# A change to a kernel

A Trainium2 kernel in Tile. Each change is traced through the code before it is run; then its result is given, and at the end why.

## The inputs

From the reference program:

~~~python
D_MODEL = 2048
BATCH = 1
SEQ = 512
DEPTH = 1
CHUNK = 64
PLE_DIM = 256
EPS = 1e-6
A_HEADS = 8
A_HEAD_DIM = 128
A_WIDTH = A_HEADS * A_HEAD_DIM
IDX_HEADS = 16
IDX_DIM = 64
TOPK_MAX = 256
R_HEADS = 8
R_KEY_DIM = 128
R_VAL_DIM = 128
R_WIDTH = R_HEADS * R_VAL_DIM
ROPE_BASE = 10000.0
N_BUCKETS = 32
MAX_DISTANCE = 128
SPLITS = (A_WIDTH, A_WIDTH, A_WIDTH, A_WIDTH,
          IDX_HEADS * IDX_DIM, IDX_DIM, IDX_HEADS,
          R_HEADS * R_KEY_DIM, R_HEADS * R_KEY_DIM,
          R_WIDTH, R_WIDTH,
          D_MODEL, D_MODEL)
IN_WIDTH = int(sum(SPLITS))
SPLIT_POINTS = tuple(int(s) for s in np.cumsum(SPLITS)[:-1])
kernel_name = 'hybrid_dsa_retention_gated_block'
_drawn_inputs = setup_inputs
def setup_inputs(seed: int = 0) -> dict:
    key = jax.random.key(seed)
    ks = jax.random.split(key, 14)
    f32 = jnp.float32
    x = jax.random.normal(ks[0], (BATCH, SEQ, D_MODEL), f32)
    p = jax.random.normal(ks[1], (DEPTH, BATCH, SEQ, PLE_DIM), f32)
    offsets = jax.random.randint(ks[2], (BATCH, 1), 0, 64) * CHUNK
    positions = (offsets + jnp.arange(SEQ)[None, :]).astype(jnp.int32)
    w_in = jax.random.normal(ks[3], (DEPTH, D_MODEL, IN_WIDTH), f32) * D_MODEL ** -0.5
    norm_gain = 1.0 + 0.02 * jax.random.normal(ks[4], (DEPTH, D_MODEL), f32)
    w_a_out = jax.random.normal(ks[5], (DEPTH, A_WIDTH, D_MODEL), f32) * A_WIDTH ** -0.5
    w_b_out = jax.random.normal(ks[6], (DEPTH, R_WIDTH, D_MODEL), f32) * R_WIDTH ** -0.5
    w_o = jax.random.normal(ks[7], (DEPTH, D_MODEL, D_MODEL), f32) * D_MODEL ** -0.5
    ret_gn_gain = 1.0 + 0.02 * jax.random.normal(ks[8], (DEPTH, R_WIDTH), f32)
    w_ple = jax.random.normal(ks[9], (DEPTH, PLE_DIM, D_MODEL), f32) * PLE_DIM ** -0.5
    w_ple_gate = jax.random.normal(ks[10], (DEPTH, D_MODEL, D_MODEL), f32) * D_MODEL ** -0.5
    rel_bias = 0.5 * jax.random.normal(ks[11], (N_BUCKETS, A_HEADS), f32)
    final_gain = 1.0 + 0.02 * jax.random.normal(ks[12], (D_MODEL,), f32)
    return {'x': x, 'p': p, 'positions': positions, 'w_in': w_in, 'norm_gain': norm_gain,
            'w_a_out': w_a_out, 'w_b_out': w_b_out, 'w_o': w_o, 'ret_gn_gain': ret_gn_gain,
            'w_ple': w_ple, 'w_ple_gate': w_ple_gate, 'rel_bias': rel_bias,
            'final_gain': final_gain}
def setup_inputs(seed=0):
    import zlib
    import numpy as np
    out = dict(_drawn_inputs(seed))
    spreads = {}
    factors = {'norm_gain': 4.383, 'ret_gn_gain': 8.0, 'rel_bias': 3.247, 'final_gain': 2.908}
    for name, (base, spread) in spreads.items():
        noise = np.random.default_rng([zlib.crc32(name.encode()), seed]).standard_normal(out[name].shape)
        drawn = base * np.exp(spread * noise) if base else spread * noise
        out[name] = __import__('jax').numpy.asarray(drawn.astype(out[name].dtype))
    for name, factor in factors.items():
        out[name] = (out[name] * factor).astype(out[name].dtype)
    return out
~~~

## The kernel

This version passes the check below. Parts that the changes do not touch are left out, as marked.

~~~python
import collections
import contextlib
import heapq
import math
import concourse.bass as bass
import concourse.tile as tile
from concourse import mybir
F32 = mybir.dt.float32
F32R = mybir.dt.float32r
BF = mybir.dt.bfloat16
I32 = mybir.dt.int32
AF = mybir.ActivationFunctionType
OP = mybir.AluOpType
L = 512
# ... lines 15 to 19 left out
NEG = -1e30
TOFF = [0, 128, 384, 768]
# ... lines 22 to 29 left out
def block_kernel(tc, xT, pT, posb, posq, w_in, w_v, w_ik, w_a, w_b, w_o, w_ple, w_gate,
                 w_gt, w_pt, fgb, tab, gains, cst, dec, out, out_a, out_b):
    nc = tc.nc
    pe, dve, act, pool, sp = nc.tensor, nc.vector, nc.scalar, nc.gpsimd, nc.sync
    with contextlib.ExitStack() as ctx:
        cp = ctx.enter_context(tc.tile_pool(name="consts", bufs=1))
        up = ctx.enter_context(tc.tile_pool(name="slots", bufs=U_BUFS))
        bp = ctx.enter_context(tc.tile_pool(name="big", bufs=BIG_BUFS))
        wp = ctx.enter_context(tc.tile_pool(name="weights", bufs=W_BUFS))
        sm = ctx.enter_context(tc.tile_pool(name="small", bufs=8))
        pp = ctx.enter_context(tc.tile_pool(name="psum", bufs=8, space=bass.MemoryType.PSUM))
        dp = ctx.enter_context(tc.tile_pool(name="dram", bufs=1, space=bass.MemoryType.DRAM))
        if MANUAL:
            ctx.enter_context(tc.manual_schedule())
        def U(name, dt=F32):
            return up.tile([128, L], dt, name=name, tag="u")
        def B(name, dt=F32):
            return bp.tile([128, 1280], dt, name=name, tag="b")
        def P(name):
            return pp.tile([128, L], F32, name=name, tag="p")
# ... lines 50 to 58 left out
        state = {"raw": 0, "split": 0, "rate": BG_RATE}
        in_raws = set()
        def raw(src, k0, nk, cols, plus=None):
            raws.append((src, k0, nk, cols, plus))
            return len(raws) - 1
        def block(src, chunks, cols=128):
            ids, k0 = [], 0
            for nk in chunks:
                ids.append(len(units))
                units.append((raw(src, k0, nk, cols), None, nk, cols))
                k0 += nk
            return ids
        def block_pair(s1, s2):
            b11, b12, b21, b22 = (s1, 0), (s2, 0), (s1, 8), (s2, 8)
            first = len(units)
            t = raw(*b12, 8, 128, b22)
            w11, w21, w22 = (raw(*b, 8, 128) for b in (b11, b21, b22))
            for r, plus in ((t, b11), (w11, b12), (w21, None), (w22, None), (t, w21), (t, None), (w11, None)):
                units.append((r, plus, 8, 128))
            return list(range(first, first + 7))
        def view(t, nk, cols):
            return t.rearrange("p a c -> p (a c)")[:, 0:nk * cols].rearrange("p (a c) -> p a c", c=cols)
        def add_block(r, b):
            src, k0 = b
            pool.dma_start(out=raw_tiles[r], in_=src[:, k0:k0 + 8, :], accum_op=OP.add)
        def load_to(n):
            need = max((u[0] for u in units[:n]), default=-1) + 1
            while state["raw"] < need:
                i = state["raw"]
                src, k0, nk, cols, plus = raws[i]
                if nk * cols <= L and i < 4:
                    t = U("wraw4").rearrange("p (a c) -> p a c", c=128)
                else:
                    t = wp.tile([128, 8, 128], F32, name="wraw", tag="wraw", bufs=RAW_BUFS)
                sp.dma_start(view(t, nk, cols), src[:, k0:k0 + nk, :])
                raw_tiles[i] = t
                if plus is not None:
                    add_block(i, plus)
                state["raw"] += 1
        def split_to(n):
            while state["split"] < min(n, len(units)):
                i = state["split"]
# ... lines 101 to 105 left out
                if i in in_raws:
                    t = wp.tile([128, 2, 512], F32R, name="whl", tag="wraw", bufs=RAW_BUFS)
                    h, l = t[:, 0:1], t[:, 1:2]
                elif nk * cols == L:
                    h, l = (U(n, F32R).rearrange("p (a c) -> p a c", c=cols) for n in ("wh4", "wl4"))
                else:
                    h, l = (view(wp.tile([128, 8, 128], F32R, name=n, tag=n), nk, cols) for n in ("wh", "wl"))
                act.activation(h, raw, AF.Copy)
                def rest(r=r, plus=plus, l=l, raw=raw, h=h):
                    if unfinished.pop(r, None) is None:
# ... lines 116 to 119 left out
                    elif plus is not None:
                        add_block(r, plus)
                unfinished[r] = rest
                later(1, rest)
                loaded[i] = (h, l)
                state["split"] += 1
        todo = collections.deque()
# ... lines 127 to 129 left out
        def later(n, f):
            if n <= 0:
                return f()
            tick[1] += 1
            heapq.heappush(soon, (tick[0] + n, tick[1], f))
        def step():
# ... lines 136 to 138 left out
            f = todo.popleft() if todo else None
            if f is not None:
# ... lines 141 to 143 left out
        def drain():
            while todo or soon:
                step()
        def ksteps(ids):
            return [(i, k) for i in ids for k in range(units[i][2])]
        def gemms(jobs, ahead=None, order=None, each=None):
            pss = [P(j[4]) for j in jobs]
            seqs = [ksteps(j[0]) for j in jobs]
            late = order is not None
            order = order or range(len(seqs[0]))
            for s in order:
                for ps, seq, (_, w, parts, c, _) in zip(pss, seqs, jobs):
                    i, k = seq[s]
                    if k == 0:
                        split_to(i + (ahead or AHEAD) - (late and s > 0))
# ... lines 159 to 162 left out
                    pe.matmul(o, h[:, k, w], a, start=(s == order[0]), stop=False)
                    pe.matmul(o, h[:, k, w], b, start=False, stop=False)
                    pe.matmul(o, l[:, k, w], a, start=False, stop=(s == order[-1]))
                    step()
                if each is not None:
                    each(s)
            return pss
        ALL = slice(0, L)
        def gemm(ids, parts, name, c=ALL, order=None):
# ... lines 172 to 182 stand in the diff
                f(t, x, y)
                done(t[:, LO], t[:, HI], i, c)
            def last():
                copy("e3", p)
                out(dve.tensor_sub, p, E["pv"], 1, HI)
                out(dve.tensor_add, r, E["e3"], 1, LO)
            after = {
                0: lambda: copy("pv", v),
                1: lambda: copy("e1", p),
                2: lambda: out(dve.tensor_sub, q, E["e1"], 0, LO),
                4: lambda: copy("e2", p),
                5: lambda: out(dve.tensor_sub, v, E["e2"], 0, HI),
                6: last,
            }
            banks = (v, p, q, r, p, v, p)
            runs = [(n, range(8), True) for n in range(7)]
            if late:
                runs[0:2] = [(n, range(7), False) for n in (0, 1)] + [(n, (7,), True) for n in (0, 1)]
            count = 0
            for n, ks, end in runs:
                i, o = ids[n], banks[n]
                if ks[0] == 0:
                    split_to(i + AHEAD - (late and n == 1))
                    load_to(i + AHEAD + LOADS)
                parts = (1, 0) if n in (4, 6) else (0, 1)
                for part in parts:
                    w, c = loaded[i][part], (ALL, LO)[part]
                    for k in ks:
                        pe.matmul(o[:, c], w[:, k], X[PRODUCTS[n]][k][:, c], start=(n < 4 and part == 0 and k == 0),
                                  stop=(part == parts[1] and k == 7), skip_group_check=True)
                        count += 1
                        if count % 2 == 0:
# ... lines 215 to 220 stand in the diff
            def parts(n, k, src, sign=1.0):
                t = U(name + n, F32R)
                act.activation(t[:, LO], src, AF.Copy, scale=sign)
                if sign > 0:
# ... lines 225 to 234 stand in the diff
                dve.tensor_sub(t2[:, LO], x[:, LO], x[:, HI])
                dve.tensor_sub(t1[:, LO], x[:, HI], y[:, HI])
                dve.tensor_sub(t1[:, HI], x[:, LO], t1[:, LO])
                dve.tensor_sub(t2[:, HI], y[:, LO], t1[:, HI])
            def one(k, i):
                if i == 0:
                    parts("a11", k, lo(k)[:, LO], -1.0)
                    parts("a12", k, hi(k)[:, LO])
                elif i == 1:
                    sums(k)
                    parts("s3", k, T[k][1][:, LO])
                elif i == 2:
                    parts("s1", k, T[k][0][:, LO])
                    parts("s2", k, T[k][0][:, HI])
                else:
                    parts("s4", k, T.pop(k)[1][:, HI])
                    parts("a22", k, hi(k)[:, HI])
            return X, one
        X_STEPS = 4
        K8 = (8, 8)
        col = lambda g, m: w_in[g + m]
        AQ, AK, AZ, IQ, RQ, RK, RZ, GA, GB = 0, 8, 16, 24, 32, 40, 48, 56, 72
        u_ik = block(w_ik, (2, 2, 4, 4, 4), 208)
        u_iq = [None] + [block(col(IQ, m), K8) for m in range(1, 8)]
        u_rv, u_av = ([block(w_v[i], (2,) * 8, 512) for i in g] for g in ((0, 1), (2, 3)))
        u_r, u_g = [], []
        for h in range(NH):
            u_r.append(block_pair(col(RQ, h), col(RK, h)))
            for n in (2 * h, 2 * h + 1):
                g, m = ((GB, 2 * n), (GA, 2 * n - 16))[n >= 8]
                u_g.append(block_pair(col(g, m), col(g, m + 1)))
        u_rz = [block_pair(col(RZ, m), col(RZ, m + 1)) for m in range(0, NH, 2)]
        u_qk = [block_pair(col(AQ, h), col(AK, h)) for h in range(NH)]
        u_az = [block_pair(col(AZ, h), col(AZ, h + 1)) for h in range(0, NH, 2)]
        u_wb = [block(w_b[m], (8,)) for m in range(16)]
        PAIRED = [m + 8 * i for m in range(8) for i in range(2)]
# ... lines 271 to 277 stand in the diff
        sp.dma_start(g_sb, gains)
        ng, fg, gn = g_sb[:, 0:16], g_sb[:, 16:32], g_sb[:, 32:40]
        xs = []
        for k in range(KT):
            if k in (1, 2, 4, 8, 12):
                load_to(state["raw"] + 1)
            if k < 10:
                t = U("xk")
                sp.dma_start(t, xT[:, k, :])
                xs.append(t)
            elif k % 2 == 0:
                t = B("xk2")
                sp.dma_start(t[:, 0:1024].rearrange("p (a c) -> p a c", a=2), xT[:, k:k + 2, :])
                xs += [t[:, 0:512], t[:, 512:1024]]
        cs = cp.tile([128, 130], F32, name="cs")
        ident, invf, halfpi = cs[:, 0:128], cs[:, 128:129], cs[:, 129:130]
# ... lines 294 to 300 stand in the diff
        hparts = []
        acc = [None, None]
        def rms_acc(src, k, c=ALL):
            sq = U("sq")
            act.activation(sq[:, c], src, AF.Square)
            i = k % 2
            if acc[i] is None:
                acc[i] = sq
            else:
                (pool, dve)[i].tensor_add(acc[i][:, c], acc[i][:, c], sq[:, c])
        warm = U("warm", BF)
        dve.memset(warm, 0.0)
        wact = cp.tile([128, 16], F32, name="wact")
        act.activation(wact, mhalf, AF.Copy)
        ps_w = P("ps_warm")
        for i in range(WARM):
            pe.matmul(ps_w, warm[:, 0:128], warm, start=(i == 0), stop=(i == WARM - 1))
        def x_split(k):
            h = U("hh", F32R)
            l = U("hl", F32R)
            act.activation(h, xs[k], AF.Copy, scale=ng[:, k:k + 1])
            dve.scalar_tensor_tensor(l, xs[k], ng[:, k:k + 1], h.bitcast(F32), op0=OP.mult, op1=OP.subtract)
            hparts.append((h, l))
        def rstd_nat(name, ts=range(NT)):
            ps = P("ps_ms")
            for t in ts:
                pe.matmul(ps[:, t:t + 1], acc[0][:, tok(t)], ones[:, 0:1], start=True, stop=True)
            r = cp.tile([128, NT], F32, name=name)
# ... lines 329 to 332 left out
        def bcast(r, name, ts=range(NT)):
# ... lines 334 to 338 left out
            act.activation(o[:, c], ps[:, c], AF.Copy)
# ... lines 340 to 346 left out
        sp.dma_start(cs, cst)
        sp.dma_start(pos_i, posb)
        sp.dma_start(posq_i, posq)
        sp.dma_start(tb, tab)
        for k in range(2, KT):
            todo.append(lambda k=k: x_split(k))
            if k in (4, 5):
                todo.append(None)
            if k == 11:
                todo.extend([None] * 5)
        for k in range(KT):
            todo.extend([lambda k=k: rms_acc(xs[k], k), None])
        ps_ikw, ps_iq0 = gemms([(u_ik, slice(0, 80), hparts, ALL, "ps_ikw"),
                                (u_ik, slice(80, 208), hparts, slice(128, L), "ps_iq")], 2)
        def iq_split(ps):
            ta = U("ta", F32R)
            tz = U("tz", F32R)
            act.activation(ta[0:64, 128:], ps[0:64, 128:], AF.Copy)
            act.activation(tz[64:128, 128:], ps[64:128, 128:], AF.Copy)
# ... lines 366 to 368 left out
        R = {}
        kraw = U("kraw")
        act.activation(kraw[:80, :], ps_ikw[:80, :], AF.Copy)
        ix = iq_split(ps_iq0)
        def f_sum():
            dve.tensor_add(acc[0], acc[0], acc[1])
        def f_rnat():
            R["nat"] = rstd_nat("r_nat")
            acc[0] = acc[1] = None
            r2w = cp.tile([128, NT], F32, name="r2w")
            dve.tensor_mul(r2w, R["nat"], R["nat"])
            dve.tensor_scalar(r2w, r2w, 2.0 ** -5, None, op0=OP.mult)
            R["r2w"] = r2w
        wq = cp.tile([128, NT, 16], F32, name="wq")
        def f_keys1():
# ... lines 384 to 389 left out
            for t in range(NT):
                c = slice(128 * t, 128 * t + 64)
                dve.tensor_scalar(kn[:, c], ps[:, c], R["nat"][:, t:t + 1], None, op0=OP.mult)
                dve.tensor_scalar(wq[:, t, :], ps[:, 128 * t + 64:128 * t + 80], R["r2w"][:, t:t + 1], None,
# ... lines 394 to 399 left out
            R["k"] = kn, kmv, krs
        def f_keys2():
            kn, kmv, krs = R["k"]
# ... lines 403 to 408 left out
            R["kd"] = kd
        def f_keys3():
            ps = P("ps_kT")
            for t in range(NT):
                pe.transpose(ps[:, tok(t)], R["kd"][:, tok(t)], ident)
            ikh = U("ikh", F32R)
            ikl = U("ikl", F32R)
            act.activation(ikh, ps, AF.Copy)
            dve.tensor_sub(ikl, ps, ikh.bitcast(F32))
            R["ik"] = ikh, ikl
        relf = U("relf")
        thr = cp.tile([128, 128], F32, name="thr")
        d3 = cp.tile([128, 3, 32], BF, name="d3")
        def f_bcast():
            R["b"] = bcast(R["nat"], "r_b")[0]
        def f_pos():
            rel_i = U("rel_i", I32)
            pool.tensor_tensor(rel_i, pos_i, pos_i[:, 0:1].to_broadcast([128, L]), op=OP.subtract)
# ... lines 427 to 430 left out
            dl = cp.tile([128, 32], F32, name="dl")
# ... lines 432 to 436 left out
        def f_rope1():
# ... lines 438 to 443 left out
            R["ang"], R["kk"] = ang, kk
        def f_turns(i):
            ang = R["ang"]
            for c in (PI_A, PI_B, PI_C, PI_D)[2 * i:2 * i + 2]:
                dve.scalar_tensor_tensor(ang, R["kk"], -c, ang, op0=OP.mult, op1=OP.add)
            if i:
                dve.tensor_scalar(ang, ang, PI_CLAMP, -PI_CLAMP, op0=OP.min, op1=OP.max)
        def f_rope2():
            ang = R["ang"]
# ... lines 453 to 456 left out
            act.activation(ct, ang, AF.Sin, scale=-1.0, bias=halfpi)
            dve.tensor_scalar(st[0:64, :], st[0:64, :], -1.0, None, op0=OP.mult)
            R["ct"], R["st"] = ct, st
        N3 = [None] * 3
        todo.extend(N3 * 3 + [f_sum] + N3 * 3 + [f_rnat] + N3 * 3 + [f_bcast, None, f_keys1] + N3 * 3 + [f_keys2] + N3 * 2 + [f_keys3] + N3 * 2)
        later(80, f_pos)
        later(96, f_rope1)
        later(104, lambda: f_turns(0))
        later(112, lambda: f_turns(1))
        later(120, f_rope2)
        def index_score(n, lhsT, t):
            ikh, ikl = R["ik"]
# ... lines 469 to 473 left out
            rl = U("relu")
            act.activation(rl[:, :ln], ps[:, :ln], AF.Relu)
            if n == 0 and t == 1:
                R["isc"] = B("isc")
            a = R["isc"][:, IOFF[t]:IOFF[t] + ln]
            if n == 0:
                dve.tensor_scalar(a, rl[:, :ln], wq[:, t, n:n + 1], None, op0=OP.mult)
            else:
                dve.scalar_tensor_tensor(a, rl[:, :ln], wq[:, t, n:n + 1], a, op0=OP.mult, op1=OP.add)
        def index_tile(m, ix):
            todo.extend(N3)
            for s in range(2):
                for t in range(1, NT):
                    todo.append(lambda s=s, t=t: index_score(2 * m + s, ix[s], t))
        index_tile(0, ix)
# ... lines 489 to 496 stand in the diff
            dve.memset(mneg[:, 0:128], 0.0)
            dve.memset(mneg[0:64, 64:128], NEG)
        todo.append(f_masks)
        state["rate"] = BG_RATES[0]
        def topk_round(t, last):
            a = R["isc"][:, IOFF[t]:IOFF[t] + 128 * (t + 1)]
            m8 = S("m8", 8)
# ... lines 504 to 516 stand in the diff
            t, gs = b
            ln = 128 * (t + 1)
            if i == 0:
                bias_e[b] = bp.tile([128, 2560], BF, name="mk", tag="b")
            q = 4 * gs[i // 4] + i % 4
            dve.tensor_scalar(bias_e[b][:, ln * i:ln * i + ln], relf[:, :ln], thr[:, q:q + 1], None, op0=OP.is_ge)
        def bias_mm(b):
            t, gs = b
# ... lines 525 to 534 left out
        def bias_out(b, ps):
# ... lines 536 to 538 left out
            act.activation(e[:, :ln * len(gs)], ps[:, :ln * len(gs)], AF.Copy)
            for n, g in enumerate(gs):
                dst = bass.AP(tensor=scr.tensor, offset=scr.offset + 16 * (g % 8) * 1280 + TOFF[t],
                              ap=[[1280, 16], [128 * 1280, NH], [1, ln]])
                later(4 * n, lambda dst=dst, n=n: act.dma_start(dst, e[:, ln * n:ln * n + ln]))
# ... lines 544 to 546 left out
        hd = dp.tile([56, 128, L], F32, name="hd")
        x_at = {(n, k): hd[8 * i + k] for i, n in enumerate(PRODUCTS) for k in range(8)}
        xn = {}
        def xn_load(k):
            for i in (k, k + 8):
                xn[i] = U("xn")
                sp.dma_start(xn[i], xT[:, i, :])
        def xn_norm(k):
            for i in (k, k + 8):
                dve.scalar_tensor_tensor(xn[i], xn[i], ng[:, i:i + 1], R["b"], op0=OP.mult, op1=OP.mult)
        _, h_step = combos(lambda k: xn[k], lambda k: xn[k + 8], "h", lambda n, k: x_at[n, k])
        bg.append(lambda: xn_load(0))
        for k in range(8):
            if k < 7:
                bg.append(lambda k=k: xn_load(k + 1))
            bg.append(lambda k=k: xn_norm(k))
            bg.extend([lambda k=k, i=i: h_step(k, i) for i in range(X_STEPS)])
        for r in range(16):
            for t in range(1, NT):
                bg.append(lambda r=r, t=t: topk_round(t, r == 15))
        bg.append(mask_store)
        banks = [(t, tuple(range(8 * t + g, 8 * t + g + n))) for t, n in enumerate((4, 2, 1, 1)) for g in range(0, 8, n)]
        for n in range(0, len(banks), 2):
            two = banks[n:n + 2]
            bg.extend([lambda b=b, i=i: bias_mask(b, i) for b in two for i in range(4 * len(b[1]))])
            bg.append(lambda two=two: later(6, lambda: bias_banks(two)))
        def split(src, name, lag=0):
            h = U(name + "h", F32R)
            l = U(name + "l", F32R)
            later(lag, lambda: act.activation(h, src, AF.Copy))
            later(lag and lag + 1, lambda: dve.tensor_sub(l, src, h.bitcast(F32)))
            return h, l
# ... lines 579 to 582 left out
        def values(ids, name, each=lambda s: None):
            pss = [P("ps_vn") for _ in range(NT)]
            seq = ksteps(ids)
            for s, (i, k) in enumerate(seq):
# ... lines 587 to 596 left out
                each(s)
            return pss
        def normal(ps, name, t, dt=F32):
            v = U(name, dt)
            act.activation(v, ps, AF.Copy, scale=R["nat"][:, t:t + 1])
            return v
        yd, bd, zd, qd, kd = (dp.tile([NH, 128, L], F32, name=n) for n in ("yd", "bd", "zd", "qd", "kd"))
        vd = dp.tile([2, 7, 128, L], F32, name="vd")
        rd = dp.tile([2, NT, 128, L], F32, name="rd")
        def retention(h):
# ... lines 607 to 609 left out
            sp.dma_start(dect[:, 0:257], dec[:, h, :])
            sp.dma_start(rv.rearrange("p (t c) -> p t c", t=NT), rd[h // 4, :, :, hc].rearrange("t p c -> p t c"))
            ct, st = R["ct"], R["st"]
            E = {}
            def rotate(i, o):
                E[i] = o
                b = U("rb")
                act.activation(b[0:64, :], o[64:128, :], AF.Copy)
                act.activation(b[64:128, :], o[0:64, :], AF.Copy)
                later(3, lambda: dve.tensor_mul(o, o, ct))
                later(5, lambda: dve.tensor_mul(b, b, st))
                later(7, lambda: dve.tensor_add(o, o, b))
                if i:
                    for n, f in steps:
                        later(n, f)
# ... lines 625 to 637 left out
            def turn(src, n):
                ps = P("ps_t")
                for t in range(n):
                    pe.transpose(ps[:, tok(t)], src[:, tok(t)], ident)
                return ps[:, 0:128 * n]
            def keys(i):
                if i == 0:
                    E["pk"] = turn(E[1], 3)
                else:
                    E["kn"] = U("kn")
                    act.activation(E["kn"][:, 0:384], E["pk"], AF.Copy, scale=dect[:, 256:257])
# ... lines 649 to 679 left out
            def scale():
# ... lines 681 to 683 left out
                    dve.tensor_scalar(yn[:, tok(t)], E["py"][:, tok(t)], mv[:, 2 * t:2 * t + 1], rs[:, t:t + 1],
                                      op0=OP.subtract, op1=OP.mult)
# ... lines 686 to 725 left out
        def gate_pair(ids, finish):
            t = B("go")
            outs = [t[:, 0:512], t[:, 512:1024]]
            have = [0, 0]
            def done(c0, c1, i, q):
                o = outs[i]
                dve.tensor_add(o[:, q], c0, c1)
                have[i] += 1
                if have[i] == 2:
                    later(1, lambda: finish(i, o))
            gemm_pair(ids, Xh, done)
        def to(dst, func):
# ... lines 738 to 766 left out
        def attention_head(h):
# ... lines 768 to 771 left out
            def loads():
                for n, d in (("aq", qd), ("ak", kd)):
                    E[n] = U(n)
                    sp.dma_start(E[n], d[h])
                E["bm"] = B("bm")
                sp.dma_start(E["bm"], scr[h])
            def mask():
                pool.dma_start(out=E["bm"], in_=mnd, accum_op=OP.add)
            def values_load():
                if h % 4 == 0:
                    av[:] = [U("av", F32R) for _ in range(6)] + [U("av3")]
                    for i, t in enumerate(av):
                        sp.dma_start(t.bitcast(F32) if i < 6 else t, vd[h // 4, i])
                E["v"] = av[0:6:2], av[1:6:2], av[6]
            def parts(n):
                E[n + "s"] = split(E[n], n)
            def logits(t):
# ... lines 789 to 794 left out
                lg = E["bm"][:, TOFF[t]:TOFF[t] + ln]
                dve.tensor_tensor_reduce(out=lg, in0=ps[:, :ln], in1=lg, scale=1.0, scalar=-3e38,
                                         op0=OP.add, op1=OP.max, accum_out=mx[:, t:t + 1])
            def exps():
                nm = S("nm", 4)
                dve.tensor_scalar(nm, mx, -1.0, None, op0=OP.mult)
                for t in range(NT):
                    lg = E["bm"][:, TOFF[t]:TOFF[t] + 128 * (t + 1)]
                    act.activation(lg, lg, AF.Exp, bias=nm[:, t:t + 1], accum_out=sums[:, t:t + 1])
            def normalize():
                ri = S("ri", 4)
                dve.reciprocal(ri, sums)
                for t in range(NT):
                    lg = E["bm"][:, TOFF[t]:TOFF[t] + 128 * (t + 1)]
                    act.activation(lg, lg, AF.Copy, scale=ri[:, t:t + 1])
            def turn(i):
# ... lines 811 to 813 left out
                for n, (j, t) in enumerate(js):
                    pe.transpose(ps[:, tok(n)], E["bm"][:, TOFF[t] + 128 * j:TOFF[t] + 128 * j + 128], ident)
            def high(i):
                if i == 0:
                    E["p"] = B("pth", F32R), B("ptl", F32R)
                n = (512, 384, 256)[i]
                act.activation(E["p"][0][:, JOFF[i]:JOFF[i] + n], E["pt", i][:, 0:n], AF.Copy)
                if i == 1:
                    E["p3"] = U("p3")
                    act.activation(E["p3"][:, 0:128], E["pt", i][:, 384:512], AF.Copy)
# ... lines 824 to 829 left out
            def outs(n):
# ... lines 831 to 833 left out
                for i in range(3 * n, min(3 * n + 3, len(seq))):
# ... lines 835 to 837 left out
                    else:
                        pe.matmul(po[:, 128 * j:], E["v"][a][j][:, hc], E["p"][b][:, JOFF[j]:JOFF[j] + L - 128 * j],
                                  start=(i == 0), stop=(i == len(seq) - 1))
                if n == 3:
                    E["oT"] = U("oT")
                    act.activation(E["oT"], po, AF.Copy)
            def gate(i):
                if i == 0:
                    E["z"] = U("z")
                    sp.dma_start(E["z"], zd[h])
                elif i == 1:
                    dve.tensor_mul(E["z"], E["z"], E["oT"])
                else:
                    aparts.append(split(E["z"], "a"))
            steps = [(-18, loads), (-8, mask), (-5, lambda: parts("aq")), (-4, lambda: parts("ak")), (4, values_load)]
            steps += [(n, lambda t=t: logits(t)) for t, n in enumerate((6, 7, 8, 9))]
            steps += [(10, exps), (13, normalize), (15, lambda: gate(0))]
            steps += [(19, lambda i=i: turn(i)) for i in range(3)]
            steps += [(n, lambda i=i: high(i)) for i, n in enumerate((20, 20, 21))]
            steps += [(n, lambda i=i: low(i)) for i, n in enumerate((21, 21, 22))]
            steps += [(n, lambda i=i: outs(i)) for i, n in enumerate((25, 25, 27, 27))]
# ... lines 859 to 861 left out
        def b_load(h):
            t = U("bk")
            sp.dma_start(t, bd[h])
            later(25, lambda: bparts.append(split(t, "b", 1)))
        for n in range(NH // 2):
            if n == NH // 2 - 1:
                while bg:
                    bg.popleft()()
                for h in range(NH):
                    later(4 + 3 * h, lambda h=h: b_load(h))
                heads = [attention_head(h) for h in range(NH)]
                later(38, heads[0].pop(0)[1])
            gate_pair(u_az[n], to(zd[2 * n:2 * n + 2], AF.Silu))
        gates = collections.deque()
        def gate_load(m):
            if m < 16:
                gates.append(U("sg"))
                sp.dma_start(gates[-1], sgb[m])
        gate_load(0)
        gate_load(1)
        for h in range(NH):
            for n, f in heads[h]:
                later(max(n + HEAD * h + 10, 0), f)
        def project_b(m):
            gate_load(m + 2)
            pw = gemm(u_wb[m], bparts, "ps_w")
            s = gates.popleft()
            dve.tensor_mul(s, pw, s)
            later(4, lambda: sp.dma_start(mbs[m], s))
# ... lines 891 to 893 left out
        Xm, x_step = combos(lambda k: merged[k], lambda k: merged[k + 8], "m")
        for m in PAIRED:
            t = B("sm")
            s, o = t[:, 0:512], t[:, 512:1024]
            sp.dma_start(s, sga[m])
            sp.dma_start(o, mbs[m])
            merged[m] = o
            pw = gemm(u_wa[m], aparts, "ps_w")
            dve.tensor_mul(s, pw, s)
            dve.tensor_add(o, o, s)
            if m >= 8:
                todo.extend([lambda k=m - 8, i=i: x_step(k, i) for i in (1, 0, 2, 3)])
# ... lines 906 to 935 stand in the diff
            if m % 4 == 0:
                split_to(i + AHEAD)
                load_to(i + AHEAD + LOADS)
            h, l = loaded[i]
            ps = P("ps_pw")
            for k in range(2):
                a, b = pparts[k]
                w = 2 * (m % 4) + k
                pe.matmul(ps, h[:, w], a, start=(k == 0), stop=False)
                pe.matmul(ps, h[:, w], b, start=False, stop=False)
                pe.matmul(ps, l[:, w], a, start=False, stop=(k == 1))
                step()
            t = U("pw")
            act.activation(t, ps, AF.Copy)
# ... lines 950 to 981 stand in the diff
        def b_rms():
            ps = P("ps_mb")
            pe.matmul(ps[:, 0:1], acc[0][:, C3], ones[:, 0:1], start=True, stop=True)
            dve.tensor_scalar(r3[:, 2:3], ps[:, 0:1], 1.0 / D, EPS, op0=OP.mult, op1=OP.add)
        def turn_r():
            ps = P("ps_rn")
# ... lines 988 to 995 stand in the diff
                if k == 0:
                    split_to(i + AHEAD)
                    load_to(i + AHEAD + LOADS)
                h, l = loaded[i]
                c = C3 if natural else A
                a, b = parts[s][0][:, c], parts[s][1][:, c]
                first, last = s == 0, s == len(seq) - 1
                for ps, j in zip(pss, ms):
# ... lines 1004 to 1007 left out
                    else:
                        pe.matmul(ps[:, A], h[:, k, tok(j)], a, start=first, stop=False)
                        pe.matmul(ps[:, A], h[:, k, tok(j)], b, start=False, stop=False)
                        pe.matmul(ps[:, A], l[:, k, tok(j)], a, start=False, stop=last)
                    step()
        pgs = [P("ps_pg") for _ in range(4)]
        wide(u_t[0], rparts, pgs, range(4), False)
        sg = [U("sg") for _ in range(4)]
        for j in range(4):
            act.activation(sg[j][:, A], pgs[j][:, A], AF.Sigmoid)
        for j in range(4):
            pw = P("ps_pw")
            wide(u_t[1], pparts, [pw], [j], False)
            y = ys[MF + j]
            dve.tensor_mul(sg[j][:, A], pw[:, A], sg[j][:, A])
            (pool if j % 2 else dve).tensor_add(y[:, A], y[:, A], sg[j][:, A])
            act.activation(sg[j][:, A], y[:, A], AF.Square)
        for j in range(4):
            dve.tensor_add(acc[0][:, A], acc[0][:, A], sg[j][:, A])
            y = ys[MF + j]
            act.activation(y[:, A], y[:, A], AF.Copy, scale=fg[:, MF + j:MF + j + 1])
        F = {}
        def a_rms():
            F["ra"] = rstd_nat("ra", range(3))
        def a_bc():
            F["ba"] = bcast(F["ra"], "ba", range(3))
# ... lines 1034 to 1045 stand in the diff
        wide(u_t[0], rparts, [pg], [0], True)
        s = U("sg")
        act.activation(s, pg, AF.Sigmoid)
        wide(u_t[1], pparts, [pw], [0], True)
        drain()
        sq = U("sq")
        for i in range(2):
            c = slice(256 * i, 256 * i + 256)
            dve.tensor_mul(s[:, c], pw[:, c], s[:, c])
            dve.tensor_add(s[:, c], s[:, c], rn[:, c])
            act.activation(sq[:, c], s[:, c], AF.Square, accum_out=r3[:, i:i + 1])
# ... lines 1057 to 1059 left out
        rl = cp.tile([128, 1], F32, name="rl")
        pool.tensor_tensor(rl, e, mhalf[:, 0:1], op=OP.pow)
        dve.tensor_mul(s, s, fgn)
        bb = [P("ps_b3") for _ in range(2)]
        for b in bb:
            pe.matmul(b[:, 0:128], rl.to_broadcast([128, 128]), ident, start=True, stop=True)
        act.activation(s, s, AF.Copy, scale=rl)
        sp.dma_start(out_b, s)
        b3 = U("b3")
        act.activation(b3[:, 0:128], bb[0][:, 0:128], AF.Copy)
        for q in range(MF // 4):
            o = U("yo")
            for i in range(4):
                m = 4 * q + i
                if i == 3:
                    pool.tensor_mul(o[:, tok(i)], ys[m][:, C3], b3[:, 0:128])
                else:
# ... lines 1077 to 1086 stand in the diff
BG_RATE = 4
BG_RATES = (2, 20, 9)
HEAD = 13
WARM = 10
MANUAL = True
THR = [None, -90, -63, -45, -31, -22, -15, -11, -7, -6, -5, -4, -3, -2, -1, 0,
       1, 2, 3, 4, 5, 6, 7, 8, 12, 16, 23, 32, 46, 64, 91]
ROW = [15, 14, 13, 12, 11, 10, 9, 8, 7, 6, 5, 4, 3, 2, 1, 0,
       17, 18, 19, 20, 21, 22, 23, 24, 25, 26, 27, 28, 29, 30, 31]
def _layout(x, p, positions, w_in, norm_gain, w_a_out, w_b_out, w_o, ret_gn_gain,
# ... lines 1097 to 1099 left out
    def tiles(w, c=128):
# ... lines 1101 to 1106 left out
    o["xT"] = np.ascontiguousarray(np.asarray(x)[0].T.reshape(KT, 128, L).transpose(1, 0, 2))
    o["pT"] = np.ascontiguousarray(np.asarray(p)[0, 0].T.reshape(2, 128, L).transpose(1, 0, 2))
    pos = np.asarray(positions)[0]
    o["posb"] = np.ascontiguousarray(np.broadcast_to(pos[None, :], (128, L)))
# ... lines 1111 to 1121 left out
    o["w_gate"] = tiles(np.asarray(w_ple_gate)[0])
    o["w_gt"] = tiles(np.asarray(w_ple_gate)[0][:, 1536:], 512)
    o["w_pt"] = tiles(np.asarray(w_ple)[0][:, 1536:], 512)
    o["fgb"] = np.ascontiguousarray(np.broadcast_to(np.asarray(final_gain)[None, 1536:], (128, 512)))
# ... lines 1126 to 1151 left out
OUTS = {"y": (128, MF, L), "ya": (128, 16 - MF, 384), "yb": (128, 512)}
# ... lines 1153 to 1158 left out
def kernel(**inputs):
# ... lines 1160 to 1164 left out
    args = [nc.dram_tensor(n, a.shape, mybir.dt.from_np(a.dtype), kind="ExternalInput").ap()
            for n, a in arrays.items()]
    for n, shape in OUTS.items():
        args.append(nc.dram_tensor(n, shape, F32, kind="ExternalOutput").ap())
# ... lines 1169 to 1172 left out
~~~

## The check

Each version is built for the chip and then run in the instruction-level simulator with its race detector on. The run must end, and the outputs must be finite and agree with the reference within bounds. A version can fail by a data race, a semaphore race, a deadlock, NaN or inf, wrong values, a read of memory that it has not written, or a refusal by the build. The simulator fills memory that was never written with NaN and refuses most reads of bytes that still belong to an earlier tile. Tile gives a tile its slot at its first write; tiles of one tag take their slots in the order in which the code first writes them, while other ready work may be reordered; a deadlock over slots is found when the kernel is built.

## Change 1, to the kernel above

~~~diff
--- before.py
+++ after.py
@@ -172,11 +172,17 @@
             return gemms([(ids, slice(0, 128), parts, c, name)], order=order)[0]
         LO, HI = slice(0, 256), slice(256, 512)
         PRODUCTS = ("s3", "a11", "a12", "s4", "s2", "a22", "s1")
-        def gemm_pair(ids, X, done, late=False):
+        def gemm_pair(ids, X, done, late=False, each=None, e_raw=False):
             p, v, q, r = (P("ps_" + n) for n in ("p", "v", "q", "r"))
             E = {}
             def copy(n, src):
-                E[n] = U(n)
+                if not e_raw:
+                    E[n] = U(n)
+                else:
+                    j = ("pv", "e1", "e2", "e3").index(n)
+                    if j % 2 == 0:
+                        E["t", j // 2] = wp.tile([128, 2, 512], F32, name="e", tag="wraw", bufs=RAW_BUFS)
+                    E[n] = E["t", j // 2][:, j % 2, :]
                 act.activation(E[n], src, AF.Copy)
             def out(f, x, y, i, c):
                 t = U("e_t")
@@ -215,6 +221,8 @@
                             step()
                 if end and n in after:
                     after[n]()
+                if end and each is not None:
+                    each(n)
         def combos(lo, hi, name, keep=None):
             X = {n: [None] * 8 for n in PRODUCTS}
             T = {}
@@ -225,10 +233,11 @@
                     dve.tensor_sub(t[:, HI], src, t[:, LO].bitcast(F32))
                 else:
                     dve.scalar_tensor_tensor(t[:, HI], src, sign, t[:, LO].bitcast(F32), op0=OP.mult, op1=OP.subtract)
-                if keep is None:
+                to = keep and keep(n, k)
+                if to is None:
                     X[n][k] = t
                 else:
-                    later(6, lambda: sp.dma_start(keep(n, k), t.bitcast(F32)))
+                    later(6, lambda: sp.dma_start(to, t.bitcast(F32)))
             def sums(k):
                 x, y = lo(k), hi(k)
                 t1, t2 = T[k] = U("t1"), U("t2")
@@ -271,7 +280,7 @@
         u_wa = {m: block(w_a[m], (8,)) for m in PAIRED}
         u_d = [block_pair(w_o[m], w_o[m + 8]) for m in range(8)]
         u_p = [block(w_ple[:, 8 * q:8 * q + 8], (8,)) for q in range(MF // 4)]
-        u_e = [block(w_gate[m], K8) for m in range(MF)]
+        u_e = [block_pair(w_gate[m], w_gate[m + 1]) for m in range(0, MF, 2)]
         u_t = block(w_gt[0], (2,) * 3 + (1,) * 10, 512), block(w_pt[0], (1, 1), 512)
         in_raws.update(u_t[0][3:3 + IN_RAWS])
         g_sb = cp.tile([128, 40], F32, name="g_sb")
@@ -294,7 +303,7 @@
         pos_i = U("pos_i", I32)
         posq_i = cp.tile([128, 128], I32, name="posq_i")
         tb = cp.tile([128, 65], F32, name="tb")
-        ones = cp.tile([128, 128], F32, name="ones")
+        ones = cp.tile([128, 16], F32, name="ones")
         dve.memset(ones, 1.0)
         mhalf = cp.tile([128, 16], F32, name="mhalf")
         dve.memset(mhalf, -0.5)
@@ -489,8 +498,9 @@
         for m in range(1, 8):
             ix = iq_split(gemm(u_iq[m], hparts, "ps_iq", slice(128, L)))
             index_tile(m, ix)
-        mneg = cp.tile([128, 1280], BF, name="mneg")
         def f_masks():
+            R["mneg"] = bp.tile([128, 2560], BF, name="mneg", tag="b")
+            mneg = R["mneg"]
             for t in range(1, NT):
                 o = IOFF[t] + 128 * t + 64
                 dve.memset(R["isc"][0:64, o:o + 64], -3.2e38)
@@ -504,13 +514,13 @@
             dve.max(m8, a)
             dve.match_replace(out=a, in_to_replace=m8, in_values=a, imm_value=-3.39e38)
             if last:
-                dve.tensor_scalar(mneg[:, TOFF[t]:TOFF[t] + 128 * (t + 1)], a, -3.3e38, NEG,
+                dve.tensor_scalar(R["mneg"][:, TOFF[t]:TOFF[t] + 128 * (t + 1)], a, -3.3e38, NEG,
                                   op0=OP.is_gt, op1=OP.mult)
         scr = dp.tile([NH, 128, 1280], F32, name="scr")
         mnd = dp.tile([128, 1280], F32, name="mnd")
         def mask_store():
             t = B("mf")
-            dve.tensor_copy(t, mneg)
+            dve.tensor_copy(t, R["mneg"][:, 0:1280])
             later(20, lambda: sp.dma_start(mnd, t))
         bias_e = {}
         def bias_mask(b, i):
@@ -906,30 +916,50 @@
         rt = {}
         rparts = [None] * 16
         pparts = []
-        def r_split(m):
-            rparts[m] = split(rt[m], "r", 1)
+        rr = dp.tile([16, 128, L], F32, name="rr")
+        rq = dp.tile([7 * R_KEPT, 128, L], F32, name="rq")
+        r_at = {(n, k): rq[R_KEPT * i + k] for i, n in enumerate(PRODUCTS) for k in range(R_KEPT)}
+        Xr, r_step = combos(lambda k: rt[k], lambda k: rt[k + 8], "r", lambda n, k: r_at.get((n, k)))
+        def r_store(m):
+            for i in (m, m + 8):
+                sp.dma_start(rr[i], rt[i])
+        def r_parts(k, gap):
+            for i in (1, 0, 2, 3):
+                todo.append(lambda i=i: r_step(k, i))
+                todo.extend([None] * gap)
+        def r_load(n, k):
+            Xr[n][k] = U("r" + n, F32R)
+            sp.dma_start(Xr[n][k].bitcast(F32), r_at[n, k])
+        def r_loads(n):
+            for k in range(R_KEPT):
+                later(9 + k, lambda k=k: r_load(PRODUCTS[n], k))
+        def p_load(k):
+            t = U("pk")
+            sp.dma_start(t, pT[:, k, :])
+            todo.append(lambda t=t: pparts.append(split(t, "p", 1)))
         for m in range(8):
-            if m < 5:
-                x2 = B("x2")
-                xc = x2[:, 0:512], x2[:, 512:1024]
-            else:
-                xc = U("x1"), U("x2")
+            x2 = B("x2")
+            xc = x2[:, 0:512], x2[:, 512:1024]
             for i in range(2):
                 sp.dma_start(xc[i], xT[:, m + 8 * i, :])
                 rt[m + 8 * i] = xc[i]
             def done(c0, c1, i, q, xc=xc):
                 dve.tensor_add(xc[i][:, q], xc[i][:, q], c0)
                 dve.tensor_add(xc[i][:, q], xc[i][:, q], c1)
+            if m:
+                todo.extend([None] * 4)
+                if m <= R_KEPT:
+                    r_parts(m - 1, 6)
+                todo.append(lambda m=m: r_store(m - 1))
             if m == 7:
-                todo.extend([None] * 24)
-                for k in range(2):
-                    t = U("pk")
-                    sp.dma_start(t, pT[:, k, :])
-                    todo.append(lambda t=t: pparts.append(split(t, "p", 1)))
-                todo.extend([None] * 20)
-            gemm_pair(u_d[m], Xm, done, late=(m == 0))
-        R_ORDER = [k + 8 * i for i in range(2) for k in range(7)] + [7, 15]
-        todo.extend([lambda k=k: r_split(k) for k in R_ORDER])
+                later(26, lambda: p_load(0))
+                later(28, lambda: p_load(1))
+                later(30, lambda: r_parts(6, 2))
+            gemm_pair(u_d[m], Xm, done, late=(m == 0), each=r_loads if m == 7 else None)
+        todo.extend([None] * 3)
+        r_parts(7, 0)
+        todo.append(lambda: r_store(7))
+        r_parts(5, 0)
         pws = []
         for m in range(MF):
             i = u_p[m // 4][0]
@@ -950,32 +980,49 @@
             pws.append(t)
         ys = []
         A, C3 = slice(0, 384), slice(384, 512)
-        rn, fgn = U("rn"), U("fgn")
-        sp.dma_start(fgn, fgb)
         ypair = {}
-        def residual(m):
-            if m < 6:
-                y = U("y")
+        def finish_y(m, s, r):
+            y = pws[m]
+            dve.tensor_mul(y, y, s)
+            pool.tensor_add(y, y, r)
+            later(4, lambda: rms_acc(y, m))
+            later(5, lambda: act.activation(y, y, AF.Copy, scale=fg[:, m:m + 1]))
+            ys.append(y)
+        def r_again(k):
+            t = B("rl")
+            for i in range(2):
+                sp.dma_start(t[:, L * i:L * i + L], rr[k + i])
+            return t[:, 0:L], t[:, L:2 * L]
+        def r_split(m, src):
+            rparts[m] = split(src, "r", 1)
+        def r_back(m):
+            if m < MF:
+                src = r_again(m)
             else:
-                if m % 2 == 0:
-                    ypair[m // 2] = B("y2")
-                y = ypair[m // 2][:, L * (m % 2):L * (m % 2) + L]
-            h, l = rparts[m]
-            pool.tensor_add(y, h.bitcast(F32), l.bitcast(F32))
-            ys.append(y)
-        def finish_y(m, s, pw, c):
-            y = ys[m]
-            dve.tensor_mul(s[:, c], pw[:, c], s[:, c])
-            dve.tensor_add(y[:, c], y[:, c], s[:, c])
-            rms_acc(y[:, c], m, c)
-            act.activation(y[:, c], y[:, c], AF.Copy, scale=fg[:, m:m + 1])
-        for m in range(MF):
-            pw = pws[m]
-            pg = gemm(u_e[m], rparts, "ps_pg", order=R_ORDER if m == 0 else None)
-            s = U("sg")
-            act.activation(s, pg, AF.Sigmoid)
-            residual(m)
-            finish_y(m, s, pw, ALL)
+                ypair[m // 2] = t = B("y2")
+                src = t[:, 0:L], t[:, L:2 * L]
+                for i in range(2):
+                    sp.dma_start(src[i], rr[m + i])
+                ys.extend(src)
+            for i in range(2):
+                later(R_BACK + 4 * i, lambda i=i: r_split(m + i, src[i]))
+        for n in range(MF // 2):
+            t = B("go")
+            outs = t[:, 0:512], t[:, 512:1024]
+            rl = {}
+            have = [0, 0]
+            def done(c0, c1, i, q, n=n, outs=outs, rl=rl, have=have):
+                o = outs[i]
+                dve.tensor_add(o[:, q], c0, c1)
+                have[i] += 1
+                if have[i] == 2:
+                    later(1, lambda: act.activation(o, o, AF.Sigmoid))
+                    later(2, lambda: finish_y(2 * n + i, o, rl["r"][i]))
+            later(20, lambda n=n, rl=rl: rl.update(r=r_again(2 * n)))
+            if n == MF // 2 - 1:
+                for j in range(8):
+                    later(R_BACK_AT[j], lambda j=j: r_back(2 * j))
+            gemm_pair(u_e[n], Xr, done, e_raw=True)
         r3 = cp.tile([128, 3], F32, name="r3")
         def b_sum():
             dve.tensor_add(acc[0], acc[0], acc[1])
@@ -988,8 +1035,9 @@
             for j in range(4):
                 pe.transpose(ps[:, tok(j)], ys[MF + j][:, C3], ident)
             act.activation(rn, ps, AF.Copy)
-        todo.extend([lambda j=j: residual(MF + j) for j in range(4)])
-        todo.extend([None] * 6 + [b_sum] + [None] * 5 + [b_rms, None, None, turn_r])
+        rn, fgn = U("rn"), U("fgn")
+        sp.dma_start(fgn, fgb)
+        todo.extend([None] * 24 + [b_sum] + [None] * 5 + [b_rms, None, None, turn_r])
         def wide(ids, parts, pss, ms, natural):
             seq = ksteps(ids)
             for s, (i, k) in enumerate(seq):
@@ -1034,12 +1082,11 @@
         def a_out(m):
             e, b = (pool, F["ba"][0]) if m in (0, 3, 6, 9, 12) else (dve, F["ba"][1])
             e.tensor_mul(ys[m][:, A], ys[m][:, A], b[:, A])
-            if m < 6:
+            if m < MF:
                 sp.dma_start(out[:, m, A], ys[m][:, A])
             elif m % 2:
                 t = ypair[m // 2][:, 0:2 * L].rearrange("p (a c) -> p a c", a=2)
-                o = out[:, m - 1:m + 1, A] if m < MF else out_a[:, m - MF - 1:m - MF + 1, :]
-                sp.dma_start(o, t[:, :, A])
+                sp.dma_start(out_a[:, m - MF - 1:m - MF + 1, :], t[:, :, A])
         todo.extend([None] * 5 + [a_rms] + [None] * 3 + [a_bc])
         todo.extend([lambda m=m: (a_out(m), a_out(m + 1)) for m in range(0, 16, 2)])
         pg, pw = P("ps_tg"), P("ps_tw")
@@ -1077,10 +1124,13 @@
                     dve.tensor_mul(o[:, tok(i)], ys[m][:, C3], bb[1][:, 0:128])
             sp.dma_start(out[:, 4 * q:4 * q + 4, C3], o.rearrange("p (a c) -> p a c", a=4))
 MF = 12
-U_BUFS = 68
+U_BUFS = 70
 BIG_BUFS = 5
 W_BUFS = 3
 RAW_BUFS = 7
+R_KEPT = 5
+R_BACK = 16
+R_BACK_AT = [2 + 7 * j for j in range(8)]
 IN_RAWS = 2
 AHEAD = 3
 LOADS = 5
~~~

### Trace

1. Hunks in order.
 - `gemm_pair` gains `each` and `e_raw`. With `e_raw`, the four E copies live in `wp` tag "wraw" (7 slots), two per tile.
 - `parts` in `combos` may keep some tiles in SBUF and send others to DRAM.
 - `u_e` becomes six `block_pair` sets instead of twelve plain blocks.
 - `ones` shrinks to 16 columns.
 - `mneg` moves from consts to pool "big", tag "b" (5 slots).
 - The output-projection phase gets DRAM tiles `rr`, `rq`, dict `Xr`, and the helpers `r_step`, `r_store`, `r_loads`, `p_load`. x2 always uses tag "b".
 - The gate phase runs `gemm_pair(u_e[n], Xr, ...)`. `pws` tiles become `ys`, and `r_back` rebuilds `rparts`.
 - `rn` and `fgn` are written later, and `a_out` changes its store shapes.
 - Constants: `U_BUFS` 68 to 70, `R_KEPT = 5`, `R_BACK = 16`.

2. `ones`: the printed readers are `rstd_nat` and `b_rms`, both taking `ones[:, 0:1]`. Column 0 is inside 16 columns. Parts of `bcast` are left out, so a wider use there cannot be seen.

3. `mneg`: a [128, 2560] BF tile is 5120 bytes, equal to 1280 F32. Is every column read by `mask_store` written? `f_masks` writes 0:128. The last `topk_round` writes 128:384, 384:768 and 768:1280 through `TOFF`. The copy reads 0:1280, so coverage is complete. Its life adds one "b" holder beside `isc`. Retention's other "b" holders are partly left out, so that total cannot be formed.

4. `keep`: for "h", `x_at[n, k]` always exists, so every tile still goes to DRAM. For "m", `keep` is None, so `to` is None and the tile is stored in X. For "r", `r_at.get((n, k))` gives an AP for k = 0..4 and None for k = 5..7. So `Xr[n][k]` is set directly for k = 5, 6, 7 and by `r_load` for k = 0..4. Every entry gets a writer.

5. Are the `rq` reads ordered after their writes? `r_parts(4)` is queued at m = 5 with gaps, and its stores follow 6 ticks later. `r_loads` starts after product 0 of m = 7. Store and load both go through the Tile DRAM tile `rq`, whose dependences are tracked. The indices `rq[5 * i + k]` reach 34 of 35. This closes.

6. `rt` for `r_parts(6, 2)` during m = 7: the adds of m = 6 were written inside its own `gemm_pair`, since `done` is called directly in `out`. `r_store(6)` is queued before the m = 7 products. For m = 7, `r_parts(7, 0)` and then `r_store(7)` come after the call has returned. "b" then holds x2 for 5, 6 and 7, which fits in five.

7. `e_raw`: pv and e1 share one tile, e2 and e3 the other. "pv" is copied at n = 0 and opens tile 0, and "e2" is copied at n = 4 and opens tile 1. The views are 512 columns of F32, the same shape as U. Two extra holders in the 7-slot "wraw" rotation leave five for weights. This is tight beside `LOADS` = 5, and the left-out lines of `split_to` decide the exact release.

8. Slots of tag "u", the changed constant. How many U tiles must be alive together in the gate phase?
 - `Xr`: `parts` makes one U tile per product and k, and `r_load` makes one U tile too. Seven products times eight k gives 56.
 - When can these be released? The matmul reads `X[PRODUCTS[n]][k]`, and the loop `for n in range(MF // 2)` passes the same `Xr` six times. The last reader of every one of the 56 is in `gemm_pair(u_e[5], ...)`.
 - `pparts`: two calls of `split`, each giving h and l, make 4. Their last readers are `wide(u_t[1], pparts, ...)`, after the gate phase.
 - `pws`: `t = U("pw")` runs for m = 0..11, giving 12. Now `y = pws[m]` in `finish_y` and `ys.append(y)` keep them to the end.
 The sum is 56 + 4 + 12 = 72, against 70 slots.

9. Could the tiles be staggered so that 72 is never reached? The first pair's products need all 56 `Xr` tiles, because its seven products walk all of `PRODUCTS`. `Xr["s3"]` is not free after product 0 of n = 0, since n = 1..5 read it again. The `r_parts(7, 0)` and `r_parts(5, 0)` entries run within about 12 steps of the `u_p` loop, which has 24. So by m = 10 all of `r_parts` and the loads issued at 9 + k ticks have asked for slots: 56 + 4 + 10 = 70 are taken before `pws[10]` has its first write. Its `act.activation(t, ps, AF.Copy)` then waits for a release.

10. Which release can come? Anything transient (T sums, Xm tiles, e_t) is already outside the 70. The remaining holders are `Xr` (freed in u_e[5]), `pparts` (freed later) and earlier `pws` (freed after output). PE could run u_e[0] product 0 ahead, because `split_to(i + AHEAD)` at m = 8 has split its first two units. Product 2 needs weights whose `act.activation(h, raw, AF.Copy)` stands behind the blocked copy in ACT order. `after[0]`, the "pv" copy, is behind it as well. PE therefore cannot reach u_e[5], and the wait never ends.

11. Even if a couple of slots were found, more are needed. `out` takes `U("e_t")` from n = 2 of the first pair, and `rms_acc` takes `sq` tiles that stay as `acc[0]` and `acc[1]`. Demand is at least 73 in the first pair and about 75 after it, so this is no one-slot borderline effect of ordering.

12. What did the old code hold here? It held `rparts` 32, `pparts` 4, `pws` 12, `ys` up to 6 and a few temporaries, about 56 to 60 of 68. The earlier stage with 56 Xm tiles held no `pws`. So the passing limit does not contradict the count.

13. Space: two more U slots add 4096 bytes, while `mneg` gives back 2560 and `ones` 448, for net growth of 1088 bytes. The small pool is partly left out, so the total cannot be formed. A refusal for space is possible but not shown.

14. Remaining places. In `r_back`, src for m ≥ 12 is loaded before its split, and `ys` gets both views. The closures `finish_y(2 * n + i, ...)` bind n by default, and `rl["r"]` is filled at tick 20, before the first completed pair. `a_out` for m < 12 stores single rows from `pws`, and odd m above stores both halves of `ypair`. Values look consistent.

15. Weighing: the slot count of tag "u" fails on every schedule, since 72 long-lived tiles face 70 slots and their releases lie behind the blocked write. The builder should find this as a cycle over slots. A space refusal would precede it but rests on unseen sums, and the "wraw" squeeze points to the same kind of failure. The forecast is a deadlock.

Verdict before the run: it deadlocks (chance of passing: 8 in 100).

### Result

The version deadlocked.

~~~text
DeadlockException: Deadlock detected!
Tile pw_15410 (needed by I-15411, InstActivation from kernel.py::979) is waiting for a slot of tag 'u' of pool 'slots' (bufs=70); all of that tag's slots are held by ph_15056, ph_15070, pl_15057, pl_15071, pw_15238, pw_15260, pw_15283, pw_15300, pw_15333, pw_15358, pw_15369, pw_15378, pw_15392, pw_15401, ra11_15047, ra11_15054, ra11_15060, ra11_15067, ra11_15074, ra11_15103, ra11_15268, ra11_15327, ra12_15100, ra12_15106, ra12_15111, ra12_15115, ra12_15119, ra12_15129, ra12_15271, ra12_15330, ra22_15138, ra22_15230, ra22_15236, ra22_15244, ra22_15249, ra22_15266, ra22_15292, ra22_15355, rs1_15 [cut]
If the tiles on a line above must be live at the same time, raise bufs= for their tag or give some of them another tag.
  line 1219, in kernel: with tile.TileContext(nc) as tc:
~~~

## Trying a fix

Steps 8 and 9 found it: pw_15410 is pws[10], with ten pw, four ph/pl and the Xr tiles (list cut) filling bufs=70. This repair lowers the held count. The early ys.extend, before finish_y(10), also misorders ys; that is mended too.

~~~diff
--- before.py
+++ after.py
@@ -931,6 +931,10 @@
             Xr[n][k] = U("r" + n, F32R)
             sp.dma_start(Xr[n][k].bitcast(F32), r_at[n, k])
+        def r_swap(n, last):
+            if n in R_SWAP and not (last and n > 2):
+                for k in range(R_KEPT):
+                    later(4 + k, lambda k=k: r_load(PRODUCTS[R_SWAP[n]], k))
         def r_loads(n):
-            for k in range(R_KEPT):
+            for k in range(0 if n in (3, 4) else R_KEPT):
                 later(9 + k, lambda k=k: r_load(PRODUCTS[n], k))
         def p_load(k):
@@ -979,5 +983,5 @@
             act.activation(t, ps, AF.Copy)
             pws.append(t)
-        ys = []
+        ys = list(pws)
         A, C3 = slice(0, 384), slice(384, 512)
         ypair = {}
@@ -988,5 +992,4 @@
             later(4, lambda: rms_acc(y, m))
             later(5, lambda: act.activation(y, y, AF.Copy, scale=fg[:, m:m + 1]))
-            ys.append(y)
         def r_again(k):
             t = B("rl")
@@ -1023,5 +1026,6 @@
                 for j in range(8):
                     later(R_BACK_AT[j], lambda j=j: r_back(2 * j))
-            gemm_pair(u_e[n], Xr, done, e_raw=True)
+            gemm_pair(u_e[n], Xr, done, e_raw=True,
+                      each=lambda i, n=n: r_swap(i, n == MF // 2 - 1))
         r3 = cp.tile([128, 3], F32, name="r3")
         def b_sum():
@@ -1130,4 +1134,5 @@
 RAW_BUFS = 7
 R_KEPT = 5
+R_SWAP = {0: 3, 1: 4, 3: 0, 4: 1}
 R_BACK = 16
 R_BACK_AT = [2 + 7 * j for j in range(8)]
~~~

For k below 5, s3 and s4 take turns, as do a11 and s2, reloaded from rq: 46 Xr tiles plus 16 make 62, and two sums and one temporary make 65 of 70. Each reload is traced after the last read of its partner and before its own product. No space is added. The exact fit of "wraw", the "b" waits in the last pair and the unseen space total remain as risks. Chance of passing: 66 in 100.

The patched version deadlocked.

~~~text
DeadlockException: Deadlock detected!
Tile wl4_17123 (needed by I-17128, InstTensorTensor from kernel.py::117) is waiting for a slot of tag 'u' of pool 'slots' (bufs=70); all of that tag's slots are held by fgn_16837, ph_15056, ph_15070, pl_15057, pl_15071, pw_15218, pw_15240, pw_15263, pw_15280, pw_15313, pw_15338, pw_15349, pw_15358, pw_15372, pw_15381, pw_15390, pw_15399, rh_16641, rh_16660, rh_16687, rh_16700, rh_16713, rh_16731, rh_16744, rh_16764, rh_16777, rh_16799, rh_16814, rh_16851, rh_16868, rh_16888, rh_16906, rh_16922, rl_16642, rl_16661, rl_16688, rl_16701, rl_16714, rl_16732, rl_16745, rl_16765, rl_16778, rl_16800,  [cut]
If the tiles on a line above must be live at the same time, raise bufs= for their tag or give some of them another tag.
  line 1224, in kernel: with tile.TileContext(nc) as tc:
~~~

### A second try, on top of the first

The run shows the first fault gone: all twelve pw tiles exist and the gate pairs are traced. A second one, which it hid, now shows in the tail. The wide call on u_t[0] is repeated at the end, so its one-chunk weights stay: eight units outside in_raws give 16 wh4/wl4 tiles, and u_t[1] gives 4. With 12 pw, 4 ph/pl, 32 rh/rl, fgn, rn and one sum, that makes 71, and wl4_17123 is likely the last; the list is cut. The four sg tiles would make 75. The line y = pws[m] set it off, because the old tail kept only six y tiles in "u" and ten in "b". Only two y2 tiles now stay in "b", so three slots there are free once the gate phase ends. Moving finished rows 6 to 11 into them restores the old tail's layout.

~~~diff
--- before.py
+++ after.py
@@ -1042,5 +1042,12 @@
         rn, fgn = U("rn"), U("fgn")
         sp.dma_start(fgn, fgb)
+        def pack(m):
+            if m % 2 == 0:
+                ypair[m // 2] = B("yk")
+            y = ypair[m // 2][:, L * (m % 2):L * (m % 2) + L]
+            dve.tensor_copy(y, ys[m])
+            ys[m] = y
         todo.extend([None] * 24 + [b_sum] + [None] * 5 + [b_rms, None, None, turn_r])
+        todo.extend([lambda m=m: pack(m) for m in range(6, MF)])
         def wide(ids, parts, pss, ms, natural):
             seq = ksteps(ids)
~~~

Six tiles leave "u" before the last wh4/wl4 pairs, so the tail falls from 75 to 69 of 70, counting sg. The copies start about 34 steps into the 64 of the first wide call, after the last scaling and rr split, when "b" holds only y2 twice. Three more fill its five slots, as before change 1. The unseen space total and left-out tail tiles remain as risks, and so does a wrong value that neither deadlock let show. Chance of passing: 66 in 100.

The patched version passed the check.

The run confirms both patches together; the patched version was not run on a chip. The patch cures both slot faults, because fewer tiles stay in "u" and `bufs` is unchanged. The `ys = list(pws)` hunk was not tested alone. The patch gives up residence of 20 `Xr` tiles, reloaded from `rq`, and adds six copies. The totals 75 and 69 of the second try are not proved: counted the same way, with all four `sg` tiles, the kernel before change 1 would need 69 of its 68 slots, and it passed; the message's list is cut. The "ten in b" are ten rows in five `y2` tiles.

## Why change 1 failed

The rule is the message's: a tile's first write waits when live tiles hold every slot of its tag. Before the change, the gate phase read the 32 `rparts` tiles, not 56 `Xr` tiles, so the twelve `pws` fitted.

The second fault obeys the same rule in the tail: weights kept for a second `wide(u_t[0], ...)` call share the tag with the twelve `pws` results still to be output. Before the change, `residual` placed rows 6 to 15 in tag "b", and the `pws` tiles ended with the gate phase.

On a chip. The build stops while the instructions are being ordered, so no program exists and nothing reaches a chip.

The trace in hindsight. The forecast was right, and steps 8 to 10 decided it. Step 14 is false where it says that the values look consistent. In the last pair `r_back(12)` runs at tick 2 + 7 × 6 = 44 and calls `ys.extend(src)`, while `ys.append(y)` for m = 10 comes only after product 5, at about tick 50. So `ys[10]` and `ys[11]` would hold the tiles of rows 12 and 13. The deadlock hid this fault, and the patched version removes it with `ys = list(pws)`. Step 12 counts too many tiles for the old code: each `pws` tile was last read in `finish_y(m, ...)`, before the next `y` was made, so `pws` and `ys` together held about 13 slots of tag "u", not 18; its conclusion stands. The trace counted the gate phase but not the tail after it, where the first try's run stopped. The doubt in step 7, that two E tiles squeeze "wraw", is settled for the build: the patched version keeps `e_raw=True` and `RAW_BUFS = 7`. The space doubt of step 13 is settled too, since `U_BUFS = 70` and `BIG_BUFS` stay. Steps 2, 7 and 13 rested partly on left-out lines of `bcast`, `split_to` and the small pool.

To carry over. When a change makes one stage's operands stay resident across a whole later loop, add up every tile of that tag by its last reader, including results collected in lists, and compare the sum at the first write of each new tile with `bufs`, in that loop and in every stage after it that still holds the results.
